# A change to a kernel

A Trainium2 kernel in raw Bass. Each change is traced through the code before it is run; then its result is given, and at the end why.

## The inputs

From the reference program:

~~~python
D_MODEL = 1024
BATCH = 1
SEQ = 512
DEPTH = 1
GDN_HEADS = 8
GDN_DK = 128
GDN_DV = 128
GDN_CONV = 4
GDN_CHUNK = 64
FOX_HEADS = 8
FOX_DH = 128
FOX_BLOCK = 128
D_FF = 4 * D_MODEL
EPS = 1e-6
GDN_QK_W = GDN_HEADS * GDN_DK
GDN_V_W = GDN_HEADS * GDN_DV
FOX_W = FOX_HEADS * FOX_DH
IN_SPLITS = (GDN_QK_W, GDN_QK_W, GDN_V_W, GDN_V_W, GDN_HEADS, GDN_HEADS,
             FOX_W, FOX_W, FOX_W, FOX_HEADS, D_MODEL, D_MODEL)
N_IN = sum(IN_SPLITS)
RET_HEADS = 4
RET_QK_DIM = 128
RET_V_DIM = 256
RET_CHUNK = 128
ATTN_Q_HEADS = 16
ATTN_KV_HEADS = 2
ATTN_HEAD_DIM = 64
WINDOW = 128
ATTN_BLOCK = 128
D_FF_2 = -(-8 * D_MODEL // (3 * 256)) * 256
ROPE_THETA = 10000.0
RET_QK = RET_HEADS * RET_QK_DIM
RET_V = RET_HEADS * RET_V_DIM
ATTN_Q = ATTN_Q_HEADS * ATTN_HEAD_DIM
ATTN_KV = ATTN_KV_HEADS * ATTN_HEAD_DIM
SPLITS = [RET_QK, RET_QK, RET_V, RET_V, ATTN_Q, ATTN_KV, ATTN_KV, D_MODEL, D_MODEL]
D_IN = sum(SPLITS)
_drawn_inputs = setup_inputs
def setup_inputs(seed=0):
    out = dict(first_inputs(seed))
    for name, value in second_inputs(seed + 1).items():
        if name != "x":
            out[name + "_2"] = value
    return out
def setup_inputs(seed=0):
    import zlib
    import numpy as np
    out = dict(_drawn_inputs(seed))
    spreads = {}
    factors = {'norm_mix_g': 3.9,
     'gdn_norm_g': 7.448,
     'fox_q_norm_g': 8.0,
     'fox_k_norm_g': 8.0,
     'norm_mlp_g': 2.804,
     'ln1_g_2': 5.96,
     'b_in_2': 3.689,
     'ret_norm_g_2': 24.643,
     'attn_sinks_2': 200.0,
     'ln2_g_2': 17.281,
     'lnf_g_2': 21.591}
    for name, (base, spread) in spreads.items():
        noise = np.random.default_rng([zlib.crc32(name.encode()), seed]).standard_normal(out[name].shape)
        drawn = base * np.exp(spread * noise) if base else spread * noise
        out[name] = __import__('jax').numpy.asarray(drawn.astype(out[name].dtype))
    for name, factor in factors.items():
        out[name] = (out[name] * factor).astype(out[name].dtype)
    return out
~~~

## The kernel

This version passes the check below. Parts that the changes do not touch are left out, as marked.

~~~python
from contextlib import ExitStack
import numpy as np
import concourse.bass as bass
from concourse import mybir
from concourse.alu_op_type import AluOpType as ALU
ACT = mybir.ActivationFunctionType
AX = mybir.AxisListType
F32 = mybir.dt.float32
F32R = mybir.dt.float32r
P = 128
T = 512
NT = T // P
D = 1024
KT = D // P
EPS = 1e-6
HEADS = 8
# ... lines 17 to 22 stand in the diff
RET_HEADS = 4
FF2_TILES = 22
KiB = 1024
def slab_order():
    order = []
    q, k, v, z = 0, D, 2 * D, 3 * D
    fq = 4 * D + 16
    fk, fv = fq + D, fq + 2 * D
    gate_a = fq + 3 * D + 8
    gate_b = gate_a + D
    for h in range(HEADS):
        order += [("w_in", 0, KT, base + h * P) for base in (q, k, v, fq, fk, fv, z)]
    for m in range(AHEAD):
        order += [("w_in", 0, KT, gate_a + m * P), ("w_in", 0, KT, gate_b + m * P)]
    for m in range(KT):
        if m >= AHEAD:
            order += [("w_in", 0, KT, gate_a + m * P), ("w_in", 0, KT, gate_b + m * P)]
        order += [("w_proj_gdn", 0, KT, m * P), ("w_proj_fox", 0, KT, m * P)]
    order += [("w_out", 0, KT, m * P) for m in range(KT)]
    for part in range(4):
        order += [("w_up", 0, KT, (8 * part + j) * P) for j in range(8)]
        order += [("w_down", 8 * part, KT, m * P) for m in range(KT)]
    rq, rk, rv, rg, aq, ak, av, ga = 0, 512, 1024, 2048, 3072, 4096, 4224, 4352
    order += [("w_in_2", 0, KT, ak), ("w_in_2", 0, KT, av)]
    for r in range(RET_HEADS):
        order += [("w_in_2", 0, KT, c) for c in (
            rq + r * P, rk + r * P, rv + 2 * r * P, rv + (2 * r + 1) * P,
            aq + 2 * r * P, aq + (2 * r + 1) * P, rg + 2 * r * P, rg + (2 * r + 1) * P)]
    for m in range(KT):
        order += [("w_in_2", 0, KT, ga + m * P), ("w_in_2", 0, KT, ga + D + m * P),
                  ("w_ret_out_2", 0, KT, m * P), ("w_attn_out_2", 0, KT, m * P)]
    order += [("w_out_2", 0, KT, m * P) for m in range(KT)]
    for part in range(3):
        n = min(8, FF2_TILES - 8 * part)
        for j in range(n):
# ... lines 58 to 64 stand in the diff
        self.first = before.end if before else 0
        self.uses0 = before.uses_end if before else [0] * SLOTS
        self.last0 = before.last_end if before else [None] * SLOTS
        self.per = [len([j for j in range(n) if j % SLOTS == s]) for s in range(SLOTS)]
        self.end = self.first + n * iters
        self.uses_end = [u + p * iters for u, p in zip(self.uses0, self.per)]
        self.last_end = [self.first + n * (iters - 1) + max(j for j in range(n) if j % SLOTS == s)
# ... lines 72 to 80 left out
    def back(self, j):
# ... lines 82 to 86 left out
        if self.iters > 1 or wrap:
# ... lines 88 to 91 left out
def program(nc, dram, out):
    order = slab_order()
# ... lines 94 to 105 left out
    phases = [ph_heads, ph_gates, ph_merge0, ph_merge1, ph_out1, ph_mlp, ph_kv, ph_ret, ph_merge2, ph_out2,
              ph_ffn, ph_ffn_end]
    assert ph_ffn_end.end == len(order)
    with ExitStack() as ctx:
# ... lines 110 to 133 left out
        br_a = at("branch_a", [P, KT, T], 80 * KiB)
        br_b = at("branch_b", [P, KT, T], 96 * KiB)
        m_hi = at("merged_hi", [P, KT, T], 80 * KiB, F32R)
# ... lines 137 to 144 left out
        mtmp = [at(f"mtmp{n}", [P, T], (192 + 2 * n) * KiB) for n in range(2)]
        h_res = at("residual", [P, KT, T], 176 * KiB)
# ... lines 147 to 151 left out
        sq_sum = small("sq_sum", [P, T])
        r_row = small("r_row", [P, T])
        r_diag = small("r_diag", [P, NT, P])
        ms_col = small("ms_col", [P, NT])
# ... lines 156 to 161 left out
        def sem(name):
            if name not in sems:
                sems[name] = ctx.enter_context(nc.semaphore(name))
            return sems[name]
# ... lines 166 to 179 left out
        def load_slab(sp, ph, i, j):
            wait_slab(sp, s_lo, ph, i, j)
            s = ph.slot(j)
            src = dram["slabs"][bass.ds(ph.index(i, j), 1), :, :].rearrange("a p n -> (a p) n")
            sp.dma_start(raw[s][:].rearrange("p k c -> p (k c)"), src).then_inc(s_raw[s], 16)
        def split_hi(act, ph, i, j):
            s = ph.slot(j)
            wait_slab(act, s_used, ph, i, j)
            act.wait_ge(s_raw[s], ph.landed(i, j))
            act.copy(w_hi[s][:], raw[s][:]).then_inc(s_hi, 1)
        def split_lo(pool, ph, i, j):
            s = ph.slot(j)
            pool.wait_ge(s_hi, ph.index(i, j) + 1)
            pool.tensor_tensor(w_lo[s][:], raw[s][:], w_hi[s][:].bitcast(F32),
                               ALU.subtract).then_inc(s_lo, 1)
        def slab_products(pe, ph, i, j, bank, x_hi, x_lo, ks=range(KT), n_k=KT):
# ... lines 196 to 198 left out
            for k in ks:
                first, last = k == 0, k == n_k - 1
# ... lines 201 to 249 left out
        gate_rows = pre("gate_rows", [P, 3, HEADS])
        gt = pre("gates_tok", [P, NT, 24])
# ... lines 252 to 258 stand in the diff
                   s5.2 s5.3 r2 th2 s5.4 v2 s5.5 s5.6 r3 s5.7 v3 sl2 sq1 s6.0 e5 s6.1 s6.2 osq s6.3 s6.4 s6.5 ssq cola
                   s6.6 s6.7 e6 orow colb""".split()
# ... lines 261 to 278 left out
        FIRST.insert(FIRST.index("s1.2"), "gates0")
        FIRST.insert(FIRST.index("s1.7"), "gates0t")
        FIRST.insert(FIRST.index("e1") + 1, "gates1")
        FIRST.insert(FIRST.index("e3") + 1, "gates2")
# ... lines 283 to 301 left out
        class Steps:
# ... lines 303 to 309 left out
                self.eng.wait_ge(self.sem, self.value())
            def rounds(self, start, per, c):
# ... lines 312 to 328 stand in the diff
            act.activation(u_hi[:, m, :], h_res[:, m, :], ACT.Copy, scale=gains[:, n, m:m + 1])\
                .then_inc(sem("u_hi"), 1)
        def part_lo(dve, n, m):
            dve.wait_ge(sem("u_hi"), n * KT + m + 1)
            dve.scalar_tensor_tensor(out=u_lo[:, m, :], in0=h_res[:, m, :], scalar=gains[:, n, m:m + 1],
                                     in1=u_hi[:, m, :].bitcast(F32), op0=ALU.mult, op1=ALU.subtract)\
                .then_inc(sem("u_lo"), 1)
        def residual_add(dve, bank, m, count=True):
            ins = dve.tensor_tensor(h_res[:, m, :], h_res[:, m, :], bank[:], ALU.add)
            ins.then_inc(sem("h_new") if count else sem("h_part"), 1)
        def norm_pool_scale(pool, n):
            pool.wait_ge(sem("norm_ms"), n + 1)
            pool.tensor_tensor(r_col[:], ms_col[:], mhalf[:, 0:NT], ALU.pow).then_inc(sem("norm_pool"), 1)
            pool.wait_ge(sem("norm_pool"), 2 * n + 1)
            pool.tensor_tensor(r_diag[:], over_tiles(ident[:]), over_cols(r_col[:]), ALU.mult)\
# ... lines 344 to 350 stand in the diff
        def norm_pe_row(pe, n):
            pe.wait_ge(sem("norm_pool"), 2 * n + 2)
            pe.matmul(bF[:], ones[:], r_diag[:].rearrange("p n c -> p (n c)"), start=True, stop=True)\
                .then_inc(sem("norm_ps"), 1)
        def norm_dve(dve, n):
            dve.wait_ge(sem("norm_ps"), 2 * n + 1)
            dve.tensor_scalar(ms_col[:], bF[:, 0:NT], 1.0 / D, EPS, ALU.mult, ALU.add).then_inc(sem("norm_ms"), 1)
# ... lines 358 to 361 left out
        def products_and_norm(pe, ph, i, j, k, bank, n):
# ... lines 363 to 366 left out
            if first and (j, k) == (0, KT - 1):
                norm_pe(pe, n)
            if first and (j, k) == (1, KT - 3):
                norm_pe_row(pe, n)
        merge_g = mtmp
        def branches_hi(act, rnd):
            act.wait_ge(sem("branches_done"), rnd + 1)
            for k in range(KT):
                for hi, br in ((a_hi, br_a), (b_hi, br_b)):
                    act.copy(hi[:, k, :], br[:, k, :]).then_inc(sem("br_hi"), 1)
        def branches_lo(dve, rnd):
            for k in range(KT):
                for n, (hi, lo, br) in enumerate(((a_hi, a_lo, br_a), (b_hi, b_lo, br_b))):
# ... lines 380 to 411 left out
        def merge_act(act, phs, rnd):
            branches_hi(act, rnd)
            def tile(ph, i, slabs, m, ahead):
                q = rnd * KT + m
                if ahead:
                    act.wait_ge(s_taken, 7 * HEADS + 2 * m + 2)
                    act.wait_ge(sem("merged"), 3 * q + 1)
# ... lines 419 to 435 left out
        def merge_dve(dve, phs, rnd, bias=None):
            def tile(ph, i, slabs, m, ahead):
                q = rnd * KT + m
                if not ahead:
                    dve.wait_ge(sem("merged"), 3 * q + 1)
                for j in range(0 if ahead else 2):
# ... lines 442 to 445 left out
                    else:
# ... lines 447 to 449 left out
                        dve.tensor_scalar(merge_g[j][:], merge_g[j][:], bias[:, bass.ds(m + KT * j, 1)], None, ALU.add)\
                            .then_inc(sem("gate_taken"), 1)
                for j in range(2):
                    dve.wait_ge(s_used, ph.index(i, slabs[2 + j]) + 1)
                    dve.wait_ge(sem("gate_tanh"), 2 * q + j + 1)
                    dve.scalar_tensor_tensor(out=merge_g[j][:], in0=merge_g[j][:], scalar=1.0, in1=(bA, bB)[j][:],
                                             op0=ALU.add, op1=ALU.mult).then_inc(sem("branch_taken"), 1)
                dve.wait_ge(sem("branch_taken"), 2 * q + 3)
                dve.tensor_tensor(merge_g[0][:], merge_g[0][:], merge_g[1][:], ALU.add).then_inc(sem("merged"), 1)
                dve.wait_ge(sem("merged"), 3 * q + 2)
                dst_hi = m_hi[:, bass.ds(m, 1), :].rearrange("p a t -> p (a t)")
                dst_lo = m_lo[:, bass.ds(m, 1), :].rearrange("p a t -> p (a t)")
                dve.tensor_scalar(dst_hi, merge_g[0][:], 0.5, None, ALU.mult).then_inc(sem("merged"), 1)
                dve.wait_ge(sem("merged"), 3 * q + 3)
                dve.scalar_tensor_tensor(out=dst_lo, in0=merge_g[0][:], scalar=0.5, in1=dst_hi.bitcast(F32),
                                         op0=ALU.mult, op1=ALU.subtract).then_inc(sem("merged"), 1)
            merge_tiles(dve, phs, rnd, tile)
        def out_pe(pe, ph, rnd, n):
            for m in range(KT):
                if m == 0:
                    pe.wait_ge(sem("merged"), 3 * KT * (rnd + 1) + 1)
                    pe.wait_ge(sem("branch_taken"), 2 * KT * (rnd + 1) + 1)
                if m >= 2:
                    pe.wait_ge(sem("h_new"), (n - 1) * KT + m - 1)
                slab_products(pe, ph, 0, m, bank_slab[m % 2][:], m_hi, m_lo)
        def out_act(act, ph, n):
            for m in range(KT):
# ... lines 477 to 489 stand in the diff
                dve.wait_ge(s_used, ph.index(0, m) + 1)
                if m == 0:
# ... lines 492 to 506 left out
        def mlp_pe(pe):
            def part(i):
                first = isinstance(i, int) and i == 0
                for j in range(16):
# ... lines 511 to 514 left out
                    elif j >= 10:
                        pe.wait_ge(sem("h_new"), KT + j - 9) if is_last(i) else \
                            pe.wait_ge(sem("h_part"), 8 * i + j - 9)
                    if j < 8:
                        if first and j == 0:
                            pe.wait_ge(sem("h_new"), KT)
# ... lines 521 to 528 left out
        def mlp_act(act):
            def part(i):
                for j in range(16):
                    split_hi(act, ph_mlp, i, j + LEAD)
                    if 1 <= j <= 8:
# ... lines 534 to 539 stand in the diff
                act.wait_ge(sem("hid_sq"), 8 * i + t + 1)
# ... lines 541 to 554 stand in the diff
                for j in range(16):
                    if 1 <= j <= 8:
                        t = j - 1
# ... lines 558 to 614 left out
        gn_sq = [kdec2, q_dec2]
        gn_th = [sc_t[:], pt2[:, 0:2, :].rearrange("p n c -> p (n c)")]
# ... lines 617 to 625 stand in the diff
        for j in range(ph_kv.n):
            FIRST2 += [f"s{j}.0"] + ([f"e{j - 1}"] if j else []) + [f"s{j}.{t}" for t in range(1, KT)]
        FIRST2.insert(FIRST2.index("s2.4"), "kva")
        FIRST2.insert(FIRST2.index("s3.6"), "kvb")
# ... lines 630 to 637 left out
        def ret_pe(pe, tiles, transposes):
            def per_round(tokens, ph, i, c):
                def slab(j, t):
                    if t == 0:
# ... lines 642 to 644 left out
                        else:
                            pe.wait_ge(sem("h_new"), 2 * KT)
# ... lines 647 to 666 left out
                def sc():
                    tiles(bB, k_r, q_r).then_inc(sem("sc_ps"), 1)
                def sp(n):
# ... lines 670 to 692 left out
                def rs():
# ... lines 694 to 699 left out
                def rr():
# ... lines 701 to 756 left out
        def ret_act(act):
            def per_round(tokens, ph, i, c):
# ... lines 759 to 778 left out
                def rs():
                    for e in range(2):
                        act.wait_ge(sem("gn_c"), 2 * c + e + 1)
                        act.activation(gn_sq[e][:], y_r[e][:], ACT.Square).then_inc(sem("gn_sq"), 1)
# ... lines 783 to 810 left out
        def ret_dve(dve, step):
# ... lines 812 to 814 left out
            def rotate(bank, src, dst, cos, sin, done):
                step(dve.tensor_tensor(rot_buf[0][:], bank[:], sin[:], ALU.mult))
                step(dve.tensor_tensor(dst[:], src[:], cos[:], ALU.mult))
                dve.tensor_tensor(dst[:], dst[:], rot_buf[0][:], ALU.add).then_inc(sem(done), 1)
            rot_buf = [None]
            def per_round(tokens, ph, i, c):
                if c is not None:
                    step.rounds(start[0], RET_STEPS, c)
                def evac(j):
                    if ph is ph_kv:
                        dst = (q_r, k_r)[j] if j < 2 else R_DEST[j - 2]
                        bias = bias_cols[:, j:j + 1]
                    else:
                        dst, bias = R_DEST[j], hb[:, j:j + 1]
# ... lines 829 to 833 left out
                    dve.tensor_tensor(dst[:], bank_slab[j % 2][:], r_row[:], ALU.mult).then_inc(sem("scaled2"), 1)
                    dve.wait_ge(sem("scaled2"), ph.index(i, j) - ph_kv.first + 1)
                    dve.tensor_scalar(dst[:], dst[:], bias, None, ALU.add).then_inc(sem("taken2"), 1)
# ... lines 837 to 871 left out
                def sp(n):
# ... lines 873 to 889 left out
                def yc():
                    dve.wait_ge(sem("gn_ps"), 3 * c + 1)
                    dve.wait_ge(sem("rot_a"), 2 * c + 2)
                    for e in range(2):
                        dve.scalar_tensor_tensor(out=y_r[e][:], in0=bA[:], scalar=-1.0 / (2 * P), in1=y_r[e][:],
                                                 op0=ALU.mult, op1=ALU.add).then_inc(sem("gn_c"), 1)
                def rs():
# ... lines 897 to 903 left out
                def yo():
# ... lines 905 to 913 left out
                    for e in range(2):
                        dst = br_a[:, bass.ds(2 * c + e, 1), :].rearrange("p a t -> p (a t)")
                        dve.tensor_tensor(dst, y_r[e][:], gn_th[e], ALU.mult).then_inc(sem("ret_out"), 1)
# ... lines 917 to 931 left out
                def sums(u):
# ... lines 933 to 935 left out
                    dve.tensor_tensor(rd2[:], ls2[:], es2[:], ALU.add).then_inc(sem("att_sum"), 1)
                    dve.wait_ge(sem("att_sum"), 4 * c + u + 1)
                    dve.reciprocal(rd2[:], rd2[:]).then_inc(sem("att_inv"), 1)
                def ev(a_):
                    dve.wait_ge(sem("att_ps"), 2 * c + a_ + 1)
                    dst = br_b[:, bass.ds(2 * c + a_, 1), :].rearrange("p a t -> p (a t)")
                    dve.tensor_scalar(dst, O_BANK[2 * a_][:], 1.0, None, ALU.mult).then_inc(sem("att_out"), 1)
# ... lines 943 to 961 left out
            dve.tensor_scalar(ms_col[:], ms_col[:], 1.0, None, ALU.mult).then_inc(sem("branches_done"), 1)
        def ret_pool(pool):
            def per_round(tokens, ph, i, c):
# ... lines 965 to 967 left out
                def rs():
# ... lines 969 to 978 left out
                stages = {"rs": rs}
# ... lines 980 to 984 left out
        def ffn_part_sem(p, m):
            return (sem("h_new"), 3 * KT + m + 1) if p == 2 else (sem("ffn_part"), 8 * p + m + 1)
        def ffn_pe(pe):
            for p, (ph, i, n) in enumerate(FFN_PARTS):
                for t in range(n):
                    for g in range(2):
                        if p == 0 and t == 0 and g == 0:
                            pe.wait_ge(sem("h_new"), 3 * KT)
# ... lines 993 to 1005 left out
                            pe.wait_ge(sem("ffn_lo"), 8 * p + k + 1)
                        slab_products(pe, ph, i, 2 * n + m, bank_slab[m % 2][:], y_hi, y_lo, ks=(k,), n_k=n)
# ... lines 1008 to 1016 stand in the diff
                        act.activation(tmp[4 + t % 2][:], tmp[t % 2][:], ACT.Tanh, scale=0.5)\
                            .then_inc(sem("ffn_tanh"), 1)
                    if j % 2 == 1 and 3 <= j <= 2 * n + 1:
# ... lines 1020 to 1025 stand in the diff
                    dve.wait_ge(sem("ffn_hi"), 8 * p + t + 1)
                    dve.scalar_tensor_tensor(out=y_lo[:, t, :], in0=tmp[2 + t % 2][:], scalar=0.5,
                                             in1=y_hi[:, t, :].bitcast(F32), op0=ALU.mult, op1=ALU.subtract)\
                        .then_inc(sem("ffn_lo"), 1)
                for t in range(n):
# ... lines 1031 to 1037 left out
                    dve.scalar_tensor_tensor(out=g[:], in0=th_[:], scalar=1.0, in1=g[:], op0=ALU.add, op1=ALU.mult)\
# ... lines 1039 to 1045 left out
                for m in range(KT):
                    dve.wait_ge(s_used, ph.index(i, 2 * n + m) + 1)
                    dve.tensor_tensor(h_res[:, m, :], h_res[:, m, :], bank_slab[m % 2][:], ALU.add)\
# ... lines 1049 to 1051 left out
            for m in range(KT):
                dve.scalar_tensor_tensor(out=h_res[:, m, :], in0=h_res[:, m, :], scalar=gains[:, 4, m:m + 1],
                                         in1=r_row[:], op0=ALU.mult, op1=ALU.mult).then_inc(sem("result"), 1)
# ... lines 1055 to 1098 stand in the diff
            ffn_dve(dve)
        block = ctx.enter_context(nc.Block())
        @block.sync
        def _(sp):
            h_view = dram["x_t"].rearrange("(k p) t -> p k t", p=P)
            for name, dst, src in (
                ("ld_x", h_res[:], h_view),
# ... lines 1106 to 1108 left out
                sp.dma_start(dst, src).then_inc(sem(name), 16)
            for j in range(ph_heads.n):
                s = ph_heads.slot(j)
                if j == SLOTS:
                    for dst, src in ((upper, "upper"), (conv_w, "conv_w"), (level_mask, "level_mask"),
                                     (neg_mask, "neg_mask")):
                        sp.dma_start(dst[:], dram[src]).then_inc(sem("ld_head"), 16)
# ... lines 1116 to 1122 stand in the diff
                        sp.dma_start(dst[:], dram[name]).then_inc(sem("ld_tab2"), 16)
                if ph is ph_out1:
                    sp.wait_ge(sem("merged"), 3 * AHEAD + 1)
                    sp.dma_start(h_res[:], h_view).then_inc(sem("ld_x"), 16)
                start = 1 if ph is ph_heads else 0
                if ph.iters - start > 1:
                    with sp.Fori(start, ph.iters) as i:
                        for j in range(ph.n):
                            load_slab(sp, ph, i, j)
# ... lines 1132 to 1140 stand in the diff
            sp.wait_ge(sem("stored"), 16 * KT)
        @block.tensor
        def _(pe):
            pe.wait_ge(sem("setup_dve"), 1)
            norm_pe(pe, 0)
            def tiles(out_, lhs, rhs, start=True, stop=True):
# ... lines 1147 to 1155 left out
            def head_round(tokens, i, c):
                ph, ph_i = (ph_gates, 0) if isinstance(i, int) and i == HEADS else (ph_heads, i)
                def slab(j, t):
# ... lines 1159 to 1162 left out
                    if isinstance(i, int) and i == 0 and j == 0:
                        pe.wait_ge(sem("u_lo"), t + 1)
                        if t == 4:
                            norm_pe_row(pe, 0)
# ... lines 1167 to 1214 left out
                def tkv():
# ... lines 1216 to 1219 left out
                def kk():
                    pe.wait_ge(sem("decays"), 2 * c + 2)
                    tiles(bA, ck, ck).then_inc(sem("kk_qk_ps"), 1)
                def qk():
                    pe.wait_ge(sem("kv_scaled"), 2 * c + 1)
                    tiles(bB, ck, cq).then_inc(sem("kk_qk_ps"), 1)
                def xt():
                    pe.wait_ge(sem("kv_scaled"), 2 * c + 2)
                    pe.wait_ge(sem("z0"), c + 1)
                    transposes(bC, zi).then_inc(sem("x0_ps"), 1)
                def level_y(l):
# ... lines 1231 to 1236 left out
                    tiles(bA, atm[l % 2], xi).then_inc(sem("y_ps"), 1)
                def level_x(l):
# ... lines 1239 to 1243 left out
                    if l < LEVELS - 1:
                        tiles(bB, zi, yi).then_inc(sem("xy_ps"), 1)
                    tiles(bC, yi, zi).then_inc(sem("zy_ps"), 1)
                def vk():
                    pe.wait_ge(sem("z_new"), 6 * c + 6)
                    tiles(bA, zi, vp).then_inc(sem("val_kc_ps"), 1)
                    tiles(bB, kp, zi).then_inc(sem("val_kc_ps"), 1)
# ... lines 1251 to 1299 left out
                stages = {"gates0": gates0, "gates0t": gates0t, "gates2": gates2, "ssq": ssq, "fvt": fvt_, "rows": rows,
                          "frows": frows, "tkv": tkv, "kk": kk, "qk": qk, "xt": xt, "vk": vk, "osq": osq,
# ... lines 1302 to 1305 left out
                for n in range(NT):
# ... lines 1307 to 1309 left out
                    stages[f"S{n}"] = lambda n=n: logits(n)
                    stages[f"T{n}"] = lambda n=n: probs_t(n)
# ... lines 1312 to 1318 stand in the diff
            for k in range(KT):
                act.activation(x_sq[k][:], h_res[:, k, :], ACT.Square).then_inc(sem("x_sq"), 1)
            split_hi(act, ph_heads, 0, 0)
# ... lines 1322 to 1325 left out
            split_hi(act, ph_heads, 0, 1)
            def head_round(tokens, i, c):
                ph, ph_i = (ph_gates, 0) if isinstance(i, int) and i == HEADS else (ph_heads, i)
                def slab(j, t):
                    if t == 0:
                        split_hi(act, ph, ph_i, j + LEAD)
# ... lines 1332 to 1355 left out
                def squares(pair):
                    for x in (2 * pair, 2 * pair + 1):
# ... lines 1358 to 1361 left out
                        act.activation(sq[x][:], (cq, ck, raw_fq, raw_fk)[x][:], ACT.Square).then_inc(sem("sq"), 1)
# ... lines 1363 to 1376 left out
                def xt():
# ... lines 1378 to 1385 left out
                def osq():
                    act.wait_ge(sem("o_ps"), c + 1)
                    act.activation(osq_[:], bC[:], ACT.Square).then_inc(sem("o_read"), 1)
# ... lines 1389 to 1400 left out
                stages = {"gates0t": gates0t, "gates1": gates1, "gates2": gates2, "sq0": lambda: squares(0),
                          "sq1": lambda: squares(1), "fq": fq_, "fvt": fvt_, "rows": rows, "dif": dif,
                          "frows": frows, "xt": xt, "vk": vk, "osq": osq}
# ... lines 1404 to 1407 left out
                for n in range(NT):
                    stages[f"E{n}"] = lambda n=n: probs(n)
# ... lines 1410 to 1416 stand in the diff
            dve.memset(ones[:], 1.0)
            dve.wait_ge(sem("ld_small"), 80)
            step(dve.tensor_scalar(head_gain[:, 0:1], head_gain[:, 0:1], 0.5, None, ALU.mult))
            dve.wait_ge(sem("x_sq"), 2)
            dve.tensor_tensor(sq_sum[:], x_sq[0][:], x_sq[1][:], ALU.add).then_inc(sem("dve_step"), 1)
            for k in range(2, KT):
                dve.wait_ge(sem("x_sq"), k + 1)
                dve.wait_ge(sem("dve_step"), step.n + k - 1)
                dve.tensor_tensor(sq_sum[:], sq_sum[:], x_sq[k][:], ALU.add)\
# ... lines 1426 to 1433 left out
            for n, name in enumerate(("gate_taken", "branch_taken", "merged")):
                dve.memset(rawq[n][:, 0:3], 0.0).then_inc(sem(name), 1)
            round0_end = []
            def head_round(tokens, i, c):
# ... lines 1438 to 1440 left out
                def evac(j):
                    dst = (rawq[0], rawq[1], rawq[2], raw_fq, raw_fk, raw_fv, raw_z)[j]
                    dst = dst[:, 3:3 + T] if j < 3 else dst[:]
# ... lines 1444 to 1448 left out
                    dve.tensor_tensor(dst, bank_slab[HEAD_BANK[j]][:], r_row[:], ALU.mult).then_inc(s_taken, 1)
# ... lines 1450 to 1484 left out
                def conv(x, w):
                    dst = (cq, ck, cv)[x]
# ... lines 1487 to 1501 left out
                def silu(x):
                    dve.wait_ge(sem("tanh"), 4 * (c if x == 3 else i) + x + 1)
                    src, dst = ((cq, cq), (ck, ck), (cv, cv), (raw_z, sz))[x]
# ... lines 1505 to 1545 left out
                def tkv():
# ... lines 1547 to 1553 left out
                def kk():
                    dve.wait_ge(sem("kk_qk_ps"), 2 * c + 1)
                    dve.tensor_tensor(a_t[:], bA[:], bdt[:], ALU.mult).then_inc(sem("masked"), 1)
                def qk():
                    dve.wait_ge(sem("kk_qk_ps"), 2 * c + 2)
                    dve.tensor_tensor(att[:], bB[:], adt[:], ALU.mult).then_inc(sem("masked"), 1)
                def z0():
                    dve.wait_ge(sem("atm"), 7 * c + 1)
                    dve.tensor_tensor(c4(zi[:]), over_tiles(ident[:]), c4(atm[0][:]), ALU.subtract)\
                        .then_inc(sem("z0"), 1)
# ... lines 1564 to 1581 left out
                def rec_v(n):
                    dve.wait_ge(sem("s_ps"), 3 * c + n + 1)
                    dve.scalar_tensor_tensor(out=st[:], in0=st[:], scalar=dec[:, n:n + 1], in1=bB[:, 0:P],
                                             op0=ALU.mult, op1=ALU.add).then_inc(sem("s_new"), 1)
                def osq():
                    dve.wait_ge(sem("o_norm_ps"), 2 * c + 1)
                    dve.tensor_scalar(osc[:], bA[:, 0:NT], 1.0 / P, EPS, ALU.mult, ALU.add).then_inc(sem("osc"), 1)
# ... lines 1589 to 1610 left out
                def outs(i_):
                    if i_ == NT - 1:
                        dve.wait_ge(sem("fo_ps"), c + 1)
                        dve.tensor_scalar(br_b[:, bass.ds(c, 1), :].rearrange("p a t -> p (a t)"), bF[:], 1.0, None,
                                          ALU.mult).then_inc(sem("ob"), 1)
                stages = {"gates1": gates1, "gates2": gates2, "cola": cola, "colb": colb, "dif": dif, "dt": dt,
                          "frows": frows, "tkv": tkv, "kk": kk, "qk": qk, "z0": z0, "vk": vk, "osq": osq,
# ... lines 1618 to 1634 left out
                    round0_end.append(step.n)
                else:
# ... lines 1637 to 1643 stand in the diff
            pool.wait_ge(sem("mhalf"), 1)
            for j in range(LEAD):
                split_lo(pool, ph_heads, 0, j)
            pool.wait_ge(sem("ld_small"), 80)
            norm_pool_scale(pool, 0)
            def head_round(tokens, i, c):
                ph, ph_i = (ph_gates, 0) if isinstance(i, int) and i == HEADS else (ph_heads, i)
                def slab(j, t):
                    if t == 0:
                        split_lo(pool, ph, ph_i, j + LEAD)
# ... lines 1654 to 1656 left out
                def diag():
                    pool.wait_ge(sem("cols"), c + 1)
                    for dst, mat, col in ((d_g, upper, h_small[:, Q_G, :]), (d_b, ident, cols[:, C_BK, :]),
                                          (d_q, ident, cols[:, C_RQ, :]), (d_rk, ident, rsc[:, 12:16])):
                        pool.tensor_tensor(c4(dst[:]), over_tiles(mat[:]), over_cols(col), ALU.mult)\
# ... lines 1662 to 1665 left out
                    pool.tensor_tensor(c4(d_cum[:]), c4(d_cum[:]), over_cols(h_small[:, Q_LFPREV, :]), ALU.add)\
                        .then_inc(sem("diag"), 1)
                def level(l):
                    if l == 0:
                        pool.wait_ge(sem("masked"), 2 * c + 1)
                    elif l == 2:
                        pool.wait_ge(sem("z0"), c + 1)
# ... lines 1673 to 1682 left out
                stages = {"cola": cols_, "diag": diag, "osq": osq, "z0": lambda: (level(0), level(1))}
                for l in range(2, LEVELS):
# ... lines 1685 to 1695 stand in the diff
    return out.reshape(len(out), P, KT * P)
def constants():
    r, c = np.arange(P)[:, None], np.arange(P)[None, :]
    masks = [((c // b) % 2 == 1) & ((r // b) % 2 == 0) & (r // (2 * b) == c // (2 * b))
             for b in (2 ** l for l in range(LEVELS))]
    f = np.float32
    t = np.arange(T, dtype=f)
    def rotary(d):
        half = d // 2
        inv = (f(10000.0) ** (-np.arange(half, dtype=f) / f(half))).astype(f)
        ang = (t[None, :] * inv[:, None]).astype(f)
        feature = np.arange(P) % d
        sign = np.where(feature < half, -1.0, 1.0)[:, None].astype(f)
        return np.cos(ang)[feature % half].astype(f), (np.sin(ang)[feature % half] * sign).astype(f)
    cos_r, sin_r = rotary(P)
    cos_a, sin_a = rotary(64)
    log_gamma = np.log1p(-np.exp2(-5.0 - np.arange(RET_HEADS)))
    rel = (c - r)[:, None, :]
    decay_t = np.where(rel >= 0, np.exp(log_gamma[None, :, None] * np.maximum(rel, 0)), 0.0) * P ** -0.5
    q_decay = np.exp(log_gamma[None, :, None] * (np.arange(P)[None, None, :] + 1.0)) * P ** -0.5
    k_decay = np.stack([np.exp(log_gamma[None] * (P - 1.0 - np.arange(P)[:, None])),
                        np.broadcast_to(np.exp(log_gamma * P), (P, RET_HEADS))], 2)
    return {
# ... lines 1719 to 1721 left out
        "decay_t": decay_t.astype(f), "q_decay": np.broadcast_to(q_decay, (P, RET_HEADS, P)).astype(f),
        "k_decay": k_decay.astype(f),
        "band": np.stack([np.where(c > r, 0.0, -1e30), np.where(c <= r, 0.0, -1e30)], 1).astype(f),
# ... lines 1725 to 1729 left out
def arrays_of(inp):
# ... lines 1731 to 1736 left out
    def tiles(v):
# ... lines 1738 to 1768 left out
~~~

## The check

Each version is built for the chip and then run in the instruction-level simulator with its race detector on. The run must end, and the outputs must be finite and agree with the reference within bounds. A version can fail by a data race, a semaphore race, a deadlock, NaN or inf, wrong values, a read of memory that it has not written, or a refusal by the build. The simulator fills memory that was never written with NaN and refuses most reads of bytes that still belong to an earlier tile.

## Change 1, to the kernel above

~~~diff
--- before.py
+++ after.py
@@ -17,6 +17,7 @@
 LEVELS = 7
 SCALE = float(P) ** -0.5
 SLOTS = 4
+STOP, DBGT = 0, 'a'
 DVE_STEPS, LATE_STEPS = 28, 11
 LEAD = 2
 AHEAD = 2
@@ -58,7 +59,6 @@
             order += [("w_ffn_gate_2", 0, KT, (8 * part + j) * P), ("w_ffn_up_2", 0, KT, (8 * part + j) * P)]
         order += [("w_ffn_down_2", 8 * part, n, m * P) for m in range(KT)]
     return order
-N_SLABS = len(slab_order()) + LEAD
 class Phase:
     def __init__(self, n, iters, before=None):
         self.n, self.iters = n, iters
@@ -252,7 +252,7 @@
         y2, sp2, e2 = [pre(f"tok_{n}", [P, 2 * HEADS, NT]) for n in ("y", "softplus", "e")]
         t8, gtot = [pre(f"tok_{n}", [P, HEADS, NT]) for n in ("tanh", "gtot")]
         ORDER = """th3 fq diag s0.0 s0.1 s0.2 sl3 s0.3 fvt s0.4 rows dif s0.5 frows s0.6 s0.7 s1.0 e0 dt s1.1 s1.2
-                   s1.3 tkv S0 s1.4 kk s1.5 E0 qk z0 s1.6 P0 s1.7 s2.0 s2.1 xt T0 e1 S1 s2.2 Y1 E1 s2.3 s2.4 O0 X1
+                   s1.3 tkv S0 s1.4 kk s1.5 s1.6 E0 qk z0 s1.7 P0 s2.0 s2.1 s2.2 xt T0 e1 S1 s2.3 Y1 E1 s2.4 O0 X1
                    P1 cv0.0 s2.5 Y2 T1 s2.6 s2.7 cv0.1 X2 S2 s3.0 e2 Y3 E2 cv0.2 s3.1 s3.2 O1 X3 P2 cv0.3 s3.3 Y4
                    s3.4 T2 th0 cv1.0 s3.5 X4 S3 cv1.1 s3.6 Y5 E3 cv1.2 s3.7 O2 X5 P3 s4.0 e3 cv1.3 s4.1 Y6 sl0 th1
                    s4.2 T3 X6 cv2.0 s4.3 s4.4 vk cv2.1 s4.5 O3 sl1 s4.6 r0 s4.7 s5.0 e4 sq0 cv2.2 r1 cv2.3 s5.1 v1
@@ -312,17 +312,18 @@
                 self.base, self.n = start + c * per, 0
             def straight(self, value):
                 self.base, self.n = None, value
-        def norm_pool_square(pool, n, m):
-            pool.wait_ge(sem("h_new"), (n - 1) * KT + m + 1)
+        def norm_act_square(act, n, m):
+            if m >= 3:
+                act.wait_ge(sem("norm_sum"), (n - 1) * (KT - 1) + m - 2)
+            dst = mtmp[m % 2] if m else sq_sum
+            act.activation(dst[:], h_res[:, m, :], ACT.Square).then_inc(sem("norm_sq"), 1)
+        def norm_pool_add(pool, n, m):
             if m == 0:
-                pool.tensor_tensor(sq_sum[:], h_res[:, 0, :], h_res[:, 0, :], ALU.mult).then_inc(sem("norm_sum"), 1)
                 return
-            pool.wait_ge(sem("norm_sum"), (n - 1) * KT + m)
-            pool.tensor_tensor(r_diag[:].rearrange("p n c -> p (n c)"), h_res[:, m, :], h_res[:, m, :],
-                               ALU.mult).then_inc(sem("norm_sq"), 1)
-            pool.wait_ge(sem("norm_sq"), (n - 1) * (KT - 1) + m)
-            pool.tensor_tensor(sq_sum[:], sq_sum[:], r_diag[:].rearrange("p n c -> p (n c)"), ALU.add)\
-                .then_inc(sem("norm_sum"), 1)
+            pool.wait_ge(sem("norm_sq"), (n - 1) * KT + m + 1)
+            if m > 1:
+                pool.wait_ge(sem("norm_sum"), (n - 1) * (KT - 1) + m - 1)
+            pool.tensor_tensor(sq_sum[:], sq_sum[:], mtmp[m % 2][:], ALU.add).then_inc(sem("norm_sum"), 1)
         def part_hi(act, n, m):
             if n > 0:
                 act.wait_ge(sem("h_new"), (n - 1) * KT + m + 1)
@@ -344,7 +345,7 @@
                 .then_inc(sem("norm_pool"), 1)
         def norm_pe(pe, n):
             if n > 0:
-                pe.wait_ge(sem("norm_sum"), n * KT)
+                pe.wait_ge(sem("norm_sum"), n * (KT - 1))
             for t in range(NT):
                 mm = pe.matmul(bF[:, t:t + 1], sq_sum[:, t * P:(t + 1) * P], ones[:, 0:1], start=True, stop=True)
             mm.then_inc(sem("norm_ps"), 1)
@@ -477,13 +478,15 @@
                 split_hi(act, ph, 0, m + LEAD)
                 if m >= 1:
                     part_hi(act, n, m - 1)
+                    norm_act_square(act, n, m - 1)
             part_hi(act, n, KT - 1)
+            norm_act_square(act, n, KT - 1)
         def out_pool(pool, ph, n):
             for m in range(KT):
                 split_lo(pool, ph, 0, m + LEAD)
                 if m >= 1:
-                    norm_pool_square(pool, n, m - 1)
-            norm_pool_square(pool, n, KT - 1)
+                    norm_pool_add(pool, n, m - 1)
+            norm_pool_add(pool, n, KT - 1)
             norm_pool_scale(pool, n)
         def out_dve(dve, ph, n):
             for m in range(KT):
@@ -534,6 +537,7 @@
                         hidden(i, j - 1)
                     if isinstance(i, int) and i == MLP_PARTS - 1 and j >= 9:
                         part_hi(act, 2, j - 9)
+                        norm_act_square(act, 2, j - 9)
             def hidden(i, t):
                 act.wait_ge(sem("relu"), 8 * i + t + 1)
                 act.activation(tmp[2 + t % 2][:], tmp[t % 2][:], ACT.Square).then_inc(sem("hid_sq"), 1)
@@ -541,14 +545,15 @@
                 act.copy(y_hi[:, t, :], tmp[2 + t % 2][:]).then_inc(sem("hid_hi"), 1)
             mlp_parts(act, part)
             part_hi(act, 2, KT - 1)
+            norm_act_square(act, 2, KT - 1)
         def mlp_pool(pool):
             def part(i):
                 for j in range(16):
                     split_lo(pool, ph_mlp, i, j + LEAD)
                     if is_last(i) and j >= 9:
-                        norm_pool_square(pool, 2, j - 9)
+                        norm_pool_add(pool, 2, j - 9)
             mlp_parts(pool, part)
-            norm_pool_square(pool, 2, KT - 1)
+            norm_pool_add(pool, 2, KT - 1)
             norm_pool_scale(pool, 2)
         def mlp_dve(dve):
             def part(i):
@@ -617,9 +622,9 @@
         R_DEST = [r_q, r_k, r_v[0], r_v[1], a_q[0], a_q[1], r_g[0], r_g[1]]
         ORDER2 = """rb s0.0 sw kcur s0.1 s0.2 s0.3 tv rot s0.4 s0.5 s0.6 s0.7 tk sc s1.0 e0 qd s1.1 s1.2 sp0 s1.3 sp1
                     s1.4 sp2 s1.5 s1.6 s1.7 ro s2.0 e1 sa s2.1 y2 s2.2 s2.3 rm rota s2.4 s2.5 yc s2.6 s2.7 s3.0 e2
-                    s3.1 L0 s3.2 s3.3 rs s3.4 E0 s3.5 s3.6 s3.7 M0 rr s4.0 e3 yo L1 s4.1 s4.2 T0 E1 s4.3 s4.4 O0 M1
+                    s3.1 L0 s3.2 s3.3 rs s3.4 E0 s3.5 s3.6 s3.7 M0 s4.0 rr e3 yo L1 s4.1 s4.2 T0 E1 s4.3 s4.4 O0 M1
                     s4.5 s4.6 L2 s4.7 s5.0 e4 s5.1 T1 E2 s5.2 s5.3 O1 ev0 M2 s5.4 s5.5 L3 s5.6 s5.7 s6.0 e5 T2 E3
-                    s6.1 s6.2 O2 M3 s6.3 s6.4 s6.5 s6.6 s6.7 s7.0 e6 T3 s7.1 s7.2 s7.3 O3 ev1 s7.4 s7.5 s7.6 s7.7
+                    s6.1 s6.2 O2 M3 s6.3 s6.4 s6.5 s6.6 s6.7 T3 s7.0 e6 s7.1 s7.2 O3 s7.3 ev1 s7.4 s7.5 s7.6 s7.7
                     e7""".split()
         FINE2 = [t for t in ORDER2 if not is_slab(t) and not is_evac(t)]
         FIRST2 = []
@@ -1008,9 +1013,13 @@
             norm_pe(pe, 4)
             norm_pe_row(pe, 4)
         def ffn_act(act):
+            def square(m):
+                act.wait_ge(sem("h_new"), 3 * KT + m + 1)
+                norm_act_square(act, 4, m)
             for p, (ph, i, n) in enumerate(FFN_PARTS):
                 for j in range(2 * n + KT):
-                    split_hi(act, ph, i, j + LEAD)
+                    if p < 2 or j + LEAD < 2 * n + KT:
+                        split_hi(act, ph, i, j + LEAD)
                     if j % 2 == 0 and j < 2 * n:
                         t = j // 2
                         act.wait_ge(sem("ffn_scaled"), 2 * (8 * p + t) + 1)
@@ -1020,6 +1029,9 @@
                         t = (j - 3) // 2
                         act.wait_ge(sem("ffn_act"), 8 * p + t + 1)
                         act.activation(y_hi[:, t, :], tmp[2 + t % 2][:], ACT.Copy, scale=0.5).then_inc(sem("ffn_hi"), 1)
+                    if p == 2 and j > 2 * n:
+                        square(j - 2 * n - 1)
+            square(KT - 1)
         def ffn_dve(dve):
             for p, (ph, i, n) in enumerate(FFN_PARTS):
                 def lo(t):
@@ -1055,44 +1067,84 @@
         def ffn_pool(pool):
             for p, (ph, i, n) in enumerate(FFN_PARTS):
                 for j in range(2 * n + KT):
-                    split_lo(pool, ph, i, j + LEAD)
+                    if p < 2 or j + LEAD < 2 * n + KT:
+                        split_lo(pool, ph, i, j + LEAD)
                     if p == 2 and j > 2 * n:
-                        norm_pool_square(pool, 4, j - 2 * n - 1)
-            norm_pool_square(pool, 4, KT - 1)
+                        norm_pool_add(pool, 4, j - 2 * n - 1)
+            norm_pool_add(pool, 4, KT - 1)
             norm_pool_scale(pool, 4)
-        def after_heads_pe(pe, tiles, transposes):
+        def REST_PE(pe, tiles, transposes):
+            if STOP == 1:
+                return
             merge_pe(pe, (ph_merge0, ph_merge1), 0)
+            if STOP == 2:
+                return
             out_pe(pe, ph_out1, 0, 1)
             mlp_pe(pe)
+            if STOP == 3:
+                norm_pe(pe, 2)
+                norm_pe_row(pe, 2)
+                return
             ret_pe(pe, tiles, transposes)
+            if STOP == 4:
+                return
             merge_pe(pe, (ph_merge2,), 1)
             out_pe(pe, ph_out2, 1, 3)
             ffn_pe(pe)
-        def after_heads_act(act):
+        def REST_ACT(act):
+            if STOP == 1:
+                return
             merge_act(act, (ph_merge0, ph_merge1), 0)
+            if STOP == 2:
+                return
             out_act(act, ph_out1, 1)
             mlp_act(act)
+            if STOP == 3:
+                return
             ret_act(act)
+            if STOP == 4:
+                return
             merge_act(act, (ph_merge2,), 1)
             out_act(act, ph_out2, 3)
             ffn_act(act)
-        def after_heads_pool(pool):
+        def REST_POOL(pool):
+            if STOP == 1:
+                return
             merge_pool(pool, (ph_merge0, ph_merge1), 0)
+            if STOP == 2:
+                return
             out_pool(pool, ph_out1, 1)
             mlp_pool(pool)
+            if STOP == 3:
+                return
             ret_pool(pool)
+            if STOP == 4:
+                return
             merge_pool(pool, (ph_merge2,), 1)
             out_pool(pool, ph_out2, 3)
             ffn_pool(pool)
-        def after_heads_dve(dve, step):
+        def REST_DVE(dve, step):
+            def dbg():
+                dve.tensor_scalar(ms_col[:, 0:1], ms_col[:, 0:1], 1.0, None, ALU.mult).then_inc(sem("dbg"), 1)
             dve.wait_ge(sem("oa"), HEADS)
             dve.wait_ge(sem("ob"), HEADS)
             dve.tensor_scalar(ms_col[:, 0:1], ms_col[:, 0:1], 1.0, None, ALU.mult).then_inc(sem("branches_done"), 1)
+            if STOP == 1:
+                dve.wait_ge(sem("branches_done"), 1)
+                return dbg()
             branches_lo(dve, 0)
             merge_dve(dve, (ph_merge0, ph_merge1), 0)
+            if STOP == 2:
+                dve.wait_ge(sem("merged"), 24)
+                return dbg()
             out_dve(dve, ph_out1, 1)
             mlp_dve(dve)
+            if STOP == 3:
+                return dbg()
             ret_dve(dve, step)
+            if STOP == 4:
+                dve.wait_ge(sem("branches_done"), 2)
+                return dbg()
             branches_lo(dve, 1)
             merge_dve(dve, (ph_merge2,), 1, bias_gate)
             out_dve(dve, ph_out2, 3)
@@ -1116,7 +1168,7 @@
                 if j >= SLOTS:
                     sp.wait_ge(s_lo, j - SLOTS + 1)
                 sp.dma_start(raw[s][:].rearrange("p k c -> p (k c)"), dram["slabs"][j, :, :]).then_inc(s_raw[s], 16)
-            for ph in phases:
+            for ph in phases[:{1: 2, 2: 4, 3: 6, 4: 8}.get(STOP, 99)]:
                 if ph is ph_mlp:
                     sp.wait_ge(sem("branch_taken"), 2 * KT + 1)
                     for name, dst in TAB2:
@@ -1132,9 +1184,16 @@
                 else:
                     for j in range(ph.n):
                         load_slab(sp, ph, start, j)
-            last = phases[-1]
-            for j in range(LEAD):
-                load_slab(sp, last, last.iters, j)
+            if STOP:
+                last = phases[{1: 1, 2: 3, 3: 5, 4: 7}.get(STOP, -1)]
+                for j in range(LEAD):
+                    load_slab(sp, last, last.iters, j)
+            if STOP:
+                DBG = {1: DBGT and {"a": br_a, "b": br_b}[DBGT][:], 4: DBGT and {"a": br_a, "b": br_b}[DBGT][:], 2: m_hi[:].bitcast(F32), 3: h_res[:]}[STOP]
+                sp.wait_ge(sem("dbg"), 1)
+                sp.dma_start(out.rearrange("(k p) t -> p k t", p=P), DBG).then_inc(sem("stored"), 16)
+                sp.wait_ge(sem("stored"), 16)
+                return
             for m in range(KT):
                 sp.wait_ge(sem("result"), m + 1)
                 sp.dma_start(out[m * P:(m + 1) * P, :], h_res[:, m, :]).then_inc(sem("stored"), 16)
@@ -1312,7 +1371,7 @@
                     stages[f"O{n}"] = lambda n=n: outs(n)
                 run(tokens, stages, slab, None)
             head_rounds(pe, head_round)
-            after_heads_pe(pe, tiles, transposes)
+            REST_PE(pe, tiles, transposes)
         @block.scalar
         def _(act):
             act.wait_ge(sem("ld_x"), 16)
@@ -1410,7 +1469,7 @@
                     stages[f"T{n}"] = lambda n=n: probs_t(n)
                 run(tokens, stages, slab, None)
             head_rounds(act, head_round)
-            after_heads_act(act)
+            REST_ACT(act)
         @block.vector
         def _(dve):
             step = Steps(dve, sem("dve_step"))
@@ -1637,7 +1696,7 @@
                     assert step.n == DVE_STEPS - (LATE_STEPS if ph is ph_gates else 0), step.n
             head_rounds(dve, head_round)
             step.straight(round0_end[0] + HEADS * DVE_STEPS - LATE_STEPS)
-            after_heads_dve(dve, step)
+            REST_DVE(dve, step)
         @block.gpsimd
         def _(pool):
             pool.memset(mhalf[:], -0.5).then_inc(sem("mhalf"), 1)
@@ -1685,11 +1744,11 @@
                     stages[f"Y{l - 1}"] = lambda l=l: level(l)
                 run(tokens, stages, slab, None)
             head_rounds(pool, head_round)
-            after_heads_pool(pool)
+            REST_POOL(pool)
     return nc
 def slabs_of(weights):
     order = slab_order()
-    out = np.zeros((len(order) + LEAD, P, KT, P), np.float32)
+    out = np.zeros((len(order), P, KT, P), np.float32)
     for n, (name, k0, nk, col) in enumerate(order):
         w = weights[name][k0 * P:(k0 + nk) * P, col:col + P]
         out[n, :, :nk, :] = w.reshape(nk, P, P).transpose(1, 0, 2)
~~~

### Trace

1. Hunks in order.
- Constants: `STOP, DBGT = 0, 'a'` added; `N_SLABS` removed.
- `ORDER`: slab tokens move around `E0`, `P0`, `xt`, `e1`, `Y1`.
- `norm_pool_square` becomes `norm_act_square` (ScalarE writes `sq_sum`, `mtmp`, increments `norm_sq`) and `norm_pool_add` (GpSimd adds into `sq_sum`, increments `norm_sum`).
- `norm_pe`: its wait becomes `n * (KT - 1)`.
- `out_act`, `out_pool`, `mlp_act`, `mlp_pool`, `ffn_act`, `ffn_pool`: call the two halves; the last FFN part stops splitting two slabs past its end.
- `ORDER2`: `rr` crosses `s4.0`; `T3`, `O3`, `ev1` move.
- `after_heads_*` become `REST_*` with early exits on `STOP`.
- Sync queue: phase slice, tail loads dropped, debug store under `STOP`.
- `slabs_of`: `LEAD` spare slabs removed.

2. `STOP`. It is 0, so each `STOP == k` is false. `phases[:{...}.get(STOP, 99)]` keeps all 12 phases. Neither `if STOP:` body runs, so the `DBG` dictionary is never indexed with 0. `dbg()` is defined but not called. All four `REST_*` callers are renamed. The debugging code emits nothing.

3. `N_SLABS`. No printed line reads it after removal. Its size was `len(slab_order()) + LEAD`, and `slabs_of` now gives `len(order)`. The line that declares the DRAM tensor is left out, so no finding can rest on it.

4. Does any consumer still want the two missing slabs? `FFN_PARTS` uses n = 8, 8, 6, since `FF2_TILES = 22`. In the last part the range is `2 * 6 + 8` = 20, j = 0..19. The split runs when `j + 2 < 20`, so j = 17 splits slab 19, the last, and j = 18, 19 split nothing. For p = 0 and 1 the look-ahead stays. ScalarE and GpSimd carry the same condition, so `s_hi` and `s_lo` agree. The sync queue loads every slab of every phase. `assert ph_ffn_end.end == len(order)` puts the last index at len(order) - 1, inside the smaller array. Closed.

5. Counts of the new reduction, n = 1.
- Squares m = 0..7 give 8 increments of `norm_sq`; adds m = 1..7 give 7 of `norm_sum`.
- Add 1 waits `norm_sq` >= 2, so both `sq_sum` and `mtmp[1]` are written.
- Add 4 waits `norm_sq` >= 5 and `norm_sum` >= 3.
- Add 7 waits 8 and 6, and brings `norm_sum` to 7. `norm_pe` waits `1 * 7`.
- For n = 4 the bases are 24 and 21; the last add waits 32 and 27, and `norm_pe` waits 28.
Norms 1 to 4 each run once, through out1, mlp, out2, ffn. One engine increments each semaphore, and each wait needs every increment up to its value, so no semaphore race appears.

6. Is `mtmp` reused too early? Square m = 3 writes `mtmp[1]`, last read by add 1; it waits `norm_sum` >= base + 1. Square 7 waits base + 5, the add that read square 5. Squares 1 and 2 have no such wait and rely on older orderings, so the earlier users need a look.

7. Earlier users of `mtmp` include `merge_g` in `merge_dve`. The final read increments `merged`; `out_pe` waits `3 * KT * (rnd + 1) + 1`, all of them. The product then leads through `s_used` to the residual add, then `h_new`, which `part_hi` awaits on ScalarE just before the square. So squares of n = 1 and 3 follow the merges. For n = 2 and 4, the earlier readers are GpSimd's adds of the preceding norm. These lead to `norm_sum`, `norm_pe`, `r_row`, the hidden layer and the down products before `h_new`. Ordered.

8. Does something else live at 192 to 196 KiB in the MLP? `h_res` starts at 176 KiB and takes 8 * 512 * 4 = 16384 bytes, ending exactly at 192 KiB. The other placements are mostly left out. One candidate is `TAB2`, loaded after `branch_taken` reaches 17. At that point `merge_g` is still to be read by the `merged` additions, so tables there would already collide in the passing version. The tables are therefore elsewhere. For MLP or FFN `tmp`, all hidden tiles feed every down product, hence finish before the `h_new` that releases a square. Retention destinations printed as written by `evac` are scaled by `r_row`, which follows all adds of norm 2. Nothing printed collides; the remaining addresses cannot be checked.

9. `sq_sum`: square 0 overwrites it while an older `norm_pe` might still read it. The older matmul produces `norm_ps`, from which `ms_col`, `r_diag` and `r_row` come, and later `h_new` depends on those. Square 0 has `h_new` behind it. Nothing else printed reads `sq_sum`. `r_diag` loses its scratch use.

10. `h_res` reads on ScalarE. Before the square of m, out and mlp have `part_hi(act, n, m)` with its `h_new` wait, `(n - 1) * KT + m + 1`. FFN has `act.wait_ge(sem("h_new"), 3 * KT + m + 1)`. The next writer of `h_res` is VectorE in the MLP or FFN parts, or the final gain. Its inputs depend on the norm: the MLP's and FFN's products are scaled by the norm before the hidden layer, and the final one reads `r_row` directly. The square's completion lies before `norm_sum`, so write-after-read is ordered.

11. Could ScalarE and GpSimd block each other? In `out_*` at trip m, ScalarE splits slab m + 2, then squares m - 1; GpSimd splits low m + 2, then adds m - 1. Square 3 (trip 4) waits add 1 (trip 2), which needs split-high 4 and squares 0, 1, all earlier on ScalarE. The last square 7 waits add 5 (trip 6), which needs slab 8's high split from trip 6. In the MLP, square 0 at j = 9 needs down slab 8, split at trip 6. In the FFN, square 0 at j = 13 waits `h_new` 25, which needs slab 12, split at j = 10. No cycle.

12. Operands: ScalarE Square from SBUF fp32 to SBUF fp32, and a GpSimd add of three SBUF tiles. GpSimd may not touch PSUM, as the Trainium skill's PSUM page states; none is used. The GPSIMD page warns that consecutive Pool instructions are not a barrier across cores; each add stays on the same partitions, and the chain has `norm_sum` waits anyway.

13. `ORDER`: with slab tokens removed, the stage sequence is `tkv S0 kk E0 qk z0 P0 xt T0 e1 S1 Y1 E1 O0 X1` before and after. `s2.0` still follows `P0`, and the only moves are `.1` to `.7` products. Within `ORDER` itself the split calls sit on `.0`, so ScalarE and GpSimd see the same order; TensorE only interleaves differently. `e1` still follows `s1.7`. `FIRST.insert` targets remain present.

14. `ORDER2`: `s4.0` now precedes `rr`. Slab 4's split comes at `s2.0`, and its bank is freed by `e2`, before both. `T3` precedes `s7.0` and `e6`; its inputs `M3`, `E3` are earlier, and `e5` has freed slab 7's bank. `e6` needs `s6.7`, still earlier. `O3` follows `T3`, `ev1` follows `O3`. `evac` counts through `scaled2`, whose order is unchanged. Bodies of `rr`, `T3` and `O3` are left out, but no printed wait turns backward.

15. Forecast: counts, orderings and the shortened slab array agree. The riskiest new access is the square into `mtmp[1]` and `mtmp[0]` at m = 1, 2 without a wait of its own; for n = 1 and 3 `h_new`, reached through `pe.wait_ge(sem("merged"), 3 * KT * (rnd + 1) + 1)`, orders it, and for n = 2 and 4 `h_new`, reached through `norm_sum`, `norm_pe` and `r_row`. Residual doubt lies in unseen addresses near 192 KiB and an unseen use of `N_SLABS`. A pass is expected.

Verdict before the run: it passes the check (chance of passing: 86 in 100).

### Result

The version passed the check.

## Why change 1 passed

A near version deadlocked:

~~~text
DeadlockException: Deadlock detected!
simulate(): machine quiescent with 28 timeline(s) still parked — deadlock:
  core 0 I-10317: parked on SemWait { wait: SyncWait { sync_type: semaphore, id: 230, ant_name: Some("ffn_hi"), wait_mode: sem_ge_imm, wait_value: Some(22), wait_reg: None }, receive_overhead_ns: 7 }
  core 0 I-11016: parked on SemWait { wait: SyncWait { sync_type: semaphore, id: 104, ant_name: Some("slab_hi"), wait_mode: sem_ge_imm, wait_value: Some(299), wait_reg: None }, receive_overhead_ns: 35 }
[cut]
~~~

From that version to this one:

~~~diff
--- before.py
+++ after.py
@@ -1021,6 +1021,4 @@
                     if p < 2 or j + LEAD < 2 * n + KT:
                         split_hi(act, ph, i, j + LEAD)
-                    if p == 2 and j > 2 * n:
-                        square(j - 2 * n - 1)
                     if j % 2 == 0 and j < 2 * n:
                         t = j // 2
@@ -1032,4 +1030,6 @@
                         act.wait_ge(sem("ffn_act"), 8 * p + t + 1)
                         act.activation(y_hi[:, t, :], tmp[2 + t % 2][:], ACT.Copy, scale=0.5).then_inc(sem("ffn_hi"), 1)
+                    if p == 2 and j > 2 * n:
+                        square(j - 2 * n - 1)
             square(KT - 1)
         def ffn_dve(dve):
~~~

The easiest place to break is the last FFN part on ScalarE. There n = 6, and trip j = 13, after splitting slab 15, does two things: `j % 2 == 1 and 3 <= j <= 2 * n + 1` writes `y_hi` tile 5, and `j > 2 * n` calls `square(0)`. That square waits `h_new` >= 3 * 8 + 1 = 25, the residual add after down tile 0. Down product k = 5 waits `ffn_lo` >= 22, and VectorE issues that only after `dve.wait_ge(sem("ffn_hi"), 8 * p + t + 1)` = 22, which is the copy of tile 5. So the copy must precede the square on this in-order queue. Here `square(j - 2 * n - 1)` stands after it.

The near version put the square first, and the printed part of its message fits that cycle, though the square's own wait is not in it: I-10317 is parked on `ffn_hi` >= 22, likely VectorE's `lo(5)`. I-11016 is parked on `slab_hi` >= 299. By the slab order the last part starts at index 282, so 299 is the split of its slab 16, issued at j = 14, just past the stuck trip; the waiter is likely GpSimd's `split_lo`.

The deciding rule, that a wait may not precede on its own queue the increment it depends on, comes from the code and the message. The chip was not run.

The trace in hindsight. Step 11 gave the outcome by an incomplete reason: "square 0 at j = 13 waits `h_new` 25, which needs slab 12, split at j = 10". `h_new` 25 also needs `ffn_hi` 22, issued in trip 13 itself; the order there was not examined. Its other counts recount correctly.

Step 1 lists `ev1` among the tokens that move: false. It still stands between `s7.3` and `s7.4`; only `O3` crosses `s7.3`.

Step 9, "Nothing else printed reads `sq_sum`": false. `norm_pool_add` reads it, and so does VectorE's opening sum.

Step 10, "The next writer of `h_res` is VectorE in the MLP or FFN parts": false for n = 2, where it is likely out2's `residual_add`.

Steps 3, 7, 8 and 14 leaned on left-out lines. The pass settles, for the simulator, the doubts about `N_SLABS` and addresses near 192 KiB.

To carry over. When a wait on a later result is added to an engine's loop, list every increment that the same engine still issues in that trip, and check that each one the awaited result needs stands before the wait.
